# A change to a kernel

A Trainium2 kernel in Tile for eight cores. Each change is traced through the code before it is run; then its result is given, and at the end why.

## The inputs

From the reference program:

~~~python
D_MODEL = 1024
BATCH = 1
SEQ = 1024
DEPTH = 1
CHUNK = 64
HEAD_DIM = 64
SB_HEADS = 8
SB_WIDTH = SB_HEADS * HEAD_DIM
SW_Q_HEADS = 8
SW_KV_HEADS = 2
SW_GROUP = SW_Q_HEADS // SW_KV_HEADS
SW_WIDTH = SW_Q_HEADS * HEAD_DIM
SW_KV_WIDTH = SW_KV_HEADS * HEAD_DIM
WINDOW = 128
WINDOW_CHUNKS = WINDOW // CHUNK
Q_BLOCK = 128
N_BRANCH = 2
IN_WIDTH = 3 * SB_WIDTH + SW_WIDTH + 2 * SW_KV_WIDTH + N_BRANCH * D_MODEL
IN_SPLITS = (SB_WIDTH, 2 * SB_WIDTH, 3 * SB_WIDTH,
             3 * SB_WIDTH + SW_WIDTH,
             3 * SB_WIDTH + SW_WIDTH + SW_KV_WIDTH,
             3 * SB_WIDTH + SW_WIDTH + 2 * SW_KV_WIDTH,
             3 * SB_WIDTH + SW_WIDTH + 2 * SW_KV_WIDTH + D_MODEL)
PEER_HEADS = 8
PEER_NKEYS = 128
PEER_EXPERTS = PEER_NKEYS * PEER_NKEYS
PEER_QDIM = 256
PEER_HALF = PEER_QDIM // 2
PEER_TOPK = 16
PEER_BLOCK = 128
RMS_EPS = 1e-6
kernel_name = 'hybrid_sb_swa_peer_adaln_block'
_drawn_inputs = setup_float32
def setup_float32(seed: int = 0) -> dict:
    key = jax.random.key(0)
    ks = jax.random.split(key, 16)
    f32 = jnp.float32
    d = D_MODEL
    return {
        'x': jax.random.normal(ks[0], (BATCH, SEQ, d), f32),
        'c': jax.random.normal(ks[1], (BATCH, d), f32),
        'w_ada': jax.random.normal(ks[2], (DEPTH, d, 6 * d), f32) * d ** -0.5,
        'b_ada': jax.random.normal(ks[3], (DEPTH, 6 * d), f32) * 0.01,
        'norm1_g': 1.0 + 0.02 * jax.random.normal(ks[4], (DEPTH, d), f32),
        'w_in': jax.random.normal(ks[5], (DEPTH, d, IN_WIDTH), f32) * d ** -0.5,
        'sb_proj': jax.random.normal(ks[6], (DEPTH, SB_WIDTH, d), f32) * SB_WIDTH ** -0.5,
        'sw_proj': jax.random.normal(ks[7], (DEPTH, SW_WIDTH, d), f32) * SW_WIDTH ** -0.5,
        'sw_sinks': jax.random.normal(ks[8], (DEPTH, SW_Q_HEADS), f32),
        'w_out': jax.random.normal(ks[9], (DEPTH, d, d), f32) * d ** -0.5,
        'norm2_g': 1.0 + 0.02 * jax.random.normal(ks[10], (DEPTH, d), f32),
        'peer_wq': jax.random.normal(ks[11], (DEPTH, d, PEER_HEADS * PEER_QDIM), f32) * d ** -0.5,
        'peer_sub_keys': jax.random.normal(ks[12], (DEPTH, PEER_HEADS, 2, PEER_NKEYS, PEER_HALF), f32) * PEER_HALF ** -0.5,
        'peer_u': jax.random.normal(ks[13], (DEPTH, PEER_EXPERTS, d), f32) * d ** -0.5,
        'peer_v': jax.random.normal(ks[14], (DEPTH, PEER_EXPERTS, d), f32) * PEER_HEADS ** -0.5,
        'final_g': 1.0 + 0.02 * jax.random.normal(ks[15], (d,), f32),
    }
def setup_float32(seed=0):
    import zlib
    import numpy as np
    out = dict(_drawn_inputs(seed))
    spreads = {}
    factors = {'b_ada': 3.125,
     'norm1_g': 3.929,
     'sw_sinks': 187.392,
     'norm2_g': 10.487,
     'final_g': 22.541}
    for name, (base, spread) in spreads.items():
        noise = np.random.default_rng([zlib.crc32(name.encode()), seed]).standard_normal(out[name].shape)
        drawn = base * np.exp(spread * noise) if base else spread * noise
        out[name] = jnp.asarray(drawn.astype(out[name].dtype))
    for name, factor in factors.items():
        out[name] = (out[name] * factor).astype(out[name].dtype)
    return out
def setup_inputs():
    return {k: jnp.asarray(v).astype(jnp.bfloat16) for k, v in setup_float32(0).items()}
~~~

## The kernel

This version passes the check below. Parts that the changes do not touch are left out, as marked.

~~~python
from concourse import mybir
import concourse.bass as bass
BF = mybir.dt.bfloat16
H = mybir.dt.float16
F = mybir.dt.float32
FR = mybir.dt.float32r
I32 = mybir.dt.int32
A = mybir.ActivationFunctionType
O = mybir.AluOpType
X = mybir.AxisListType.X
GROUPS = [list(range(8))]
NEG = -1.0e6
# ... lines 13 to 22 left out
def kernel(tc, ins, outs):
    with tc.sbuf_pool(name="sb", bufs=1) as P, tc.psum_pool(name="ps", bufs=1) as PS:
        body(tc, ins, outs, P, PS)
def body(tc, ins, outs, P, PS, dbg=None, stop=None):
# ... lines 27 to 29 left out
    def T(shape, dt, kb, name):
        uid[0] += 1
        return P.tile(shape, dt, name=f"{name}_{uid[0]}", tag=f"{name}_{uid[0]}", offset=int(kb * KB))
    def PA(name, dt=F):
        return PS.tile([128, 1024], dt, name=name, tag="A", bufs=2)
    def PB(name, dt=F):
        return PS.tile([128, 512 if dt == F else 1024], dt, name=name, tag="B", bufs=2)
    def P1(name, tag, dt=F):
        return PS.tile([128, 512 if dt == F else 1024], dt, name=name, tag=tag, bufs=1)
# ... lines 39 to 43 left out
    ident = T([128, 128], BF, 168, "ident")
    identh = T([128, 128], H, 168.25, "identh")
    identf = T([128, 128], F, 168.5, "identf")
    sbmask = T([128, 128], BF, 169, "sbmask")
    swbias = T([128, 256], BF, 169.25, "swbias")
    iota_b = T([128, 128], BF, 169.75, "iota_b")
    modT = T([128, 8, 6], F, 170, "modT")
    smallv = T([128, 128], F, 170.25, "smallv")
    fg_b = T([128, 1024], BF, 170.75, "fg_b")
    g1_b = T([128, 1024], F, 172.75, "g1_b")
    E16 = T([16, 2, 8, 128], FR, 176.75, "E16")
    x1 = T([128, 1024], F, 184.75, "x1")
    xown = T([128, 1024], BF, 188.75, "xown")
# ... lines 57 to 61 left out
    cvec = T([128, 8], BF, 166, "cvec")
    bada = T([1, 768], BF, 0, "bada")
    gb16 = T([8, 2, 128], BF, 1.5, "gb16")
    sink1 = T([128, 1], BF, 167.75, "sink1")
    wada = T([128, 8, 768], BF, 96, "wada")
    xb = T([128, 8, 1024], BF, 80, "xb")
    wb = T([128, 8, 640], BF, 128, "wb")
    wf = T([128, 8, 640], H, 138, "wf")
    nc.sync.dma_start(out=cvec[:], in_=ins["c"][0].rearrange("(p k) -> p k", k=8))
    nc.sync.dma_start(out=bada[:], in_=ins["b_ada"][:, :])
    xv = ins["x"][0].rearrange("(a p) d -> p a d", p=128)
    wv = ins["w_ada"][0].rearrange("(p k) n -> p k n", k=8)
    for q in range(2):
        nc.sync.dma_start(out=wada[:, 4 * q:4 * q + 4, :], in_=wv[:, 4 * q:4 * q + 4, :])
    nc.sync.dma_start(out=gb16[:, 0, :], in_=ins["norm1_g"][0].rearrange("(k p) -> k p", p=128))
    nc.sync.dma_start(out=gb16[:, 1, :], in_=ins["norm2_g"][0].rearrange("(k p) -> k p", p=128))
    nc.sync.dma_start(out=sink1[:], in_=ins["sw_sinks"][0:1, 0:1].to_broadcast([128, 1]))
    for q in range(4):
        nc.sync.dma_start(out=xb[:, 2 * q:2 * q + 2, :], in_=xv[:, 2 * q:2 * q + 2, :])
    onesf = T([128, 128], F, 4, "onesf")
    zc = T([128, 128], F, 4.5, "zc")
    mf = T([128, 128], F, 5, "mf")
    iot = T([128, 128], F, 5.5, "iot")
    d0 = T([128, 256], F, 6, "d0")
    d1 = T([128, 256], F, 7, "d1")
    slopes = T([128, 8], F, 2.25, "slopes")
    slope = T([128, 1], F, 2.5, "slope")
    nhalf, phalf = smallv[:, 112:120], smallv[:, 120:128]
    g.memset(nhalf, -0.5)
    g.memset(phalf, 0.5)
    g.memset(onesf[:], 1.0)
    g.affine_select(identf[:], onesf[:], pattern=[[-1, 128]], compare_op=O.is_equal, fill=0.0, base=0, channel_multiplier=1)
    v.tensor_copy(ident[:], identf[:])
    v.tensor_copy(identh[:], identf[:])
    g.memset(zc[:], 0.0)
    g.affine_select(mf[:], zc[:], pattern=[[-1, 128]], compare_op=O.is_gt, fill=NEG, base=0, channel_multiplier=1)
    v.tensor_copy(sbmask[:], mf[:])
    g.iota(iot[:], pattern=[[1, 128]], base=0, channel_multiplier=0, allow_small_or_imprecise_dtypes=True)
    v.tensor_copy(iota_b[:], iot[:])
    for w in range(2):
        v.tensor_copy(E16[:, w, :, :], identf[0:16, 8 * w:8 * w + 8].unsqueeze(2).to_broadcast([16, 8, 128]))
    for h in range(8):
        g.memset(slopes[:, h:h + 1], -8.0 * 2.0 ** (-(h + 1)))
    nc.sync.dma_start(out=slope[:], in_=slopes[:, bass.ds(pid, 1)])
    g.iota(nidx[:], pattern=[[1, 128]], base=0, channel_multiplier=0)
    off = 0
    for a in range(8):
        n = 16 // (a + 1)
        g.iota(payl[:, off:off + n], pattern=[[1, n]], base=16 * a, channel_multiplier=0)
        off += n
    g.iota(payl[:, 42:50], pattern=[[16, 8]], base=128, channel_multiplier=0)
    with tc.high_priority(offset=-300):
        g.iota(d0[:], pattern=[[-1, 256]], base=128, channel_multiplier=1, allow_small_or_imprecise_dtypes=True)
        v.tensor_scalar(d1[:], d0[:], -1.0, None, op0=O.mult)
        v.tensor_tensor(d0[:], d0[:], d1[:], O.max)
        v.tensor_scalar(d0[:], d0[:], slope[:, 0:1], None, op0=O.mult)
        v.memset(d0[0:64, 0:64], NEG)
        v.memset(d0[0:64, 192:256], NEG)
        v.memset(d0[64:128, 0:128], NEG)
        v.tensor_copy(swbias[:], d0[:])
    csf = T([128, 8], F, 166.25, "csf")
    csh = T([128, 8], H, 166.5, "csh")
    one1 = T([1, 1], H, 166.75, "one1")
    mymod = T([128, 6], F, 167, "mymod")
    s.activation(csf[:], cvec[:], A.Silu)
    v.tensor_copy(csh[:], csf[:])
    v.memset(one1[:], 1.0)
    ps_m = PB("ps_m")
    for j in range(6):
        for k in range(8):
            pe.matmul(ps_m[:, j:j + 1], wada[:, k, j * 128:(j + 1) * 128], csh[:, k:k + 1], start=(k == 0), stop=False)
        pe.matmul(ps_m[:, j:j + 1], bada[0:1, j * 128:(j + 1) * 128], one1[:], start=False, stop=True)
    v.tensor_copy(mymod[:], ps_m[:, 0:6])
    exchange(modT[:], mymod[:], repeat="R p j -> S p R j")
    mod = modT[:].rearrange("p r j -> p (r j)")
    wi = ins["w_in"][0].rearrange("(k p) n -> p k n", p=128)
    v.tensor_copy(wb[0:1, 0, 0:1], mymod[0:1, 0:1])
    for c0, n, src in ((0, 64, pid * 64 + 1536), (64, 64, pid * 64), (128, 64, kvh * 64 + 2048), (192, 64, pid * 64 + 512),
                       (256, 64, pid * 64 + 1024), (320, 64, kvh * 64 + 2176), (384, 128, pid * 128 + 2304), (512, 128, pid * 128 + 3328)):
        nc.sync.dma_start(out=wb[:, :, c0:c0 + n], in_=wi[:, :, bass.ds(src, n)])
    urs = []
    uv = ins["peer_u"][0].rearrange("(a p) d -> p a d", p=128)
    for q in range(4):
# ... lines 145 to 150 stand in the diff
    for i in range(2):
        pe.transpose(ps_g[:, i * 8:i * 8 + 8], gb16[0:8, i, :], ident[0:8, 0:8])
    v.tensor_copy(gvec[:].rearrange("p a k -> p (a k)"), ps_g[:, 0:16])
    a1, a2 = smallv[:, 32:40], smallv[:, 40:48]
    v.scalar_tensor_tensor(a1, mod[:, 8:16], 1.0, gvec[:, 0, :], O.add, O.mult)
    v.scalar_tensor_tensor(a2, mod[:, 32:40], 1.0, gvec[:, 1, :], O.add, O.mult)
    xT = T([128, 8, 1024], BF, 112, "xT")
    jk = T([128, 1024], BF, 8, "jk")
    jk2 = T([128, 1024], BF, 10, "jk2")
    ssc = smallv[:, 0:8]
    cs16 = smallv[:, 8:24]
    rstd_c, std_c = smallv[:, 8:16], smallv[:, 16:24]
    for a in range(8):
        if a % 4 == 3:
            v.scalar_tensor_tensor(jk2[:], xb[:, a, :], 1.0, xb[:, a, :], O.mult, O.mult, accum_out=ssc[:, a:a + 1])
        else:
            s.activation(jk[:], xb[:, a, :], A.Square, accum_out=ssc[:, a:a + 1])
    for a in range(8):
        pt = P1("pt", "CD"[a % 2], BF)
        for k in range(8):
# ... lines 171 to 239 stand in the diff
        for n in range((W + 511) // 512):
            c0, c1 = n * 512, min(W, n * 512 + 512)
            pe.matmul(z[:, c0:c1], qT[:, j * 128:(j + 1) * 128], kT[1][:, c0:c1], start=True, stop=True, skip_group_check=True)
            if c1 == W:
                pe.matmul(z[:, W - 128:W], ident[:], sbmask[:], start=False, stop=True, skip_group_check=True)
        return z, W
    sinkc = smallv[:, 48:49]
    v.tensor_copy(sinkc, sink1[:])
    mx, nm, den, es = smallv[:, 56:64], smallv[:, 64:72], smallv[:, 72:80], smallv[:, 80:88]
    pw = T([128, 8, 256], H, 0, "pw")
    pT = T([128, 8, 256], H, 4, "pT")
# ... lines 251 to 258 stand in the diff
        off = 8 * KB + 512 * sum(range(j + 2, 9))
        z, W = zmm(j)
        Ls[j] = T([128, W], F, off / KB, "L")
        s.activation(Ls[j][:], z[:, 0:W], A.Softplus, scale=0.125)
    def scan(j):
        L = Ls[j]
        v.tensor_tensor_scan(L[:, ::-1], L[:, ::-1], L[:, ::-1], 0.0, O.add, O.max)
    def second(j):
        zs[j] = zmm(j)
    def weights(j):
# ... lines 269 to 275 stand in the diff
        for k in range(8):
            pe.matmul(pv[:, 0:128], xT[:, k, a * 128:(a + 1) * 128], wf[:, k, 256:384], start=(k == 0), stop=False)
        pe.matmul(pv[:, 0:128], std_r[:, a * 128:(a + 1) * 128], bias2[:, 256:384], start=False, stop=True)
        s.activation(vt[:, a, :], pv[:, 0:128], A.Copy, scale=rstd_c[:, a:a + 1])
    def window(q):
        scw = P1("scw", "CD"[q % 2])
        sv = scw[:].rearrange("p (a n) -> p a n", n=256)
        scs[q] = sv
        for b in range(2):
            a = 2 * q + b
            qb = qT[:, a * 128:(a + 1) * 128]
            if a == 0:
                pe.matmul(sv[:, b, 0:128], qb, kT[0][:, 0:128], start=True, stop=True, skip_group_check=True)
                pe.matmul(sv[:, b, 128:256], qb, kT[0][:, 0:128], start=False, stop=True, skip_group_check=True)
            else:
                pe.matmul(sv[:, b, :], qb, kT[0][:, (a - 1) * 128:(a + 1) * 128], start=(b == 0), stop=True, skip_group_check=True)
            pe.matmul(sv[:, b, :], ident[:], swbias[:], start=False, stop=True, skip_group_check=True)
    def wmax(q):
        sv = scs[q]
        if q == 0:
            v.memset(sv[:, 0, 0:128], 8 * NEG)
        hs = slice(2 * q, 2 * q + 2)
        v.tensor_reduce(mx[:, hs], sv[:, :, :], X, O.max)
        v.tensor_scalar(mx[:, hs], mx[:, hs], 0.125, sinkc, op0=O.mult, op1=O.max)
        v.tensor_scalar(nm[:, hs], mx[:, hs], -1.0, None, op0=O.mult)
    def wexp(q):
        for b in range(2):
            a = 2 * q + b
            s.activation(pw[:, a, :], scs[q][:, b, :], A.Exp, bias=nm[:, a:a + 1], scale=0.125, accum_out=den[:, a:a + 1])
    def wnorm(hf):
        hs = slice(hf * 4, hf * 4 + 4)
        s.activation(es[:, hs], nm[:, hs], A.Exp, bias=sinkc, scale=1.0)
# ... lines 308 to 314 stand in the diff
            pe.transpose(pt2[:, b * 128:(b + 1) * 128], pw[:, hf * 4 + b // 2, (b % 2) * 128:(b % 2 + 1) * 128], identh[:])
        v.tensor_copy(pT[:, hf * 4:hf * 4 + 4, :].rearrange("p a n -> p (a n)"), pt2[:])
    def turn(j):
        W = 128 * (j + 1)
# ... lines 319 to 326 stand in the diff
            pe.matmul(py[0:64, (j % 4) * 128:(j % 4 + 1) * 128], vt[:, i, 0:64], atT[:, i * 128:(i + 1) * 128], start=(i == 0), stop=(i == j))
    def outs_sw(hf, py):
        for a in range(hf * 4, hf * 4 + 4):
            o = py[64:128, (a % 4) * 128:(a % 4 + 1) * 128]
            if a > 0:
                pe.matmul(o, vt[:, a - 1, 64:128], pT[:, a, 0:128], start=True, stop=False)
            pe.matmul(o, vt[:, a, 64:128], pT[:, a, 128:256], start=(a == 0), stop=True)
# ... lines 334 to 345 stand in the diff
        for k in range(8):
            pe.transpose(pu[:, k * 128:(k + 1) * 128], urs[i // 4][:, i % 4, k * 128:(k + 1) * 128], ident[:])
        dst = UT[:, i, :, :].rearrange("p k e -> p (k e)")
        if i % 2 == 0:
# ... lines 350 to 368 stand in the diff
        window(2)
        values(4)
        first(2)
        wmax(3)
        wmax(2)
        values(3)
        first(1)
# ... lines 376 to 381 stand in the diff
        scan(1)
# ... lines 383 to 458 stand in the diff
        psm = [PA("psA"), PA("psB")]
        for n in range(2):
            r4 = slice(n * 4, n * 4 + 4)
            for i, mm in ((0, m1), (1, m2)):
                for r in range(4 * n, 4 * n + 4):
                    for q in range(4):
                        pe.matmul(psm[i][:, r * 128:(r + 1) * 128], projs[i][:, q, r * 128:(r + 1) * 128], ys[:, i, q, :], start=(q == 0), stop=(q == 3))
                v.scalar_tensor_tensor(mm[:, r4, :], gr[:, r4, i, :], 1.0, psm[i][:, n * 512:(n + 1) * 512].rearrange("p (r t) -> p r t", r=4), O.add, O.mult)
            v.tensor_tensor(mT[:, r4, :], m1[:, r4, :], m2[:, r4, :], O.add)
        ss2 = smallv[:, 88:92]
        xn2 = T([128, 1024], H, 18, "xn2")
        for n in range(2):
            cs = slice(n * 512, (n + 1) * 512)
            pso = PB("pso")
            for k in range(8):
                pe.matmul(pso[:], mT[:, k, :], wo[:, k, cs], start=(k == 0), stop=(k == 7))
# ... lines 475 to 481 stand in the diff
        g.tensor_tensor(ss2[:, 2:3], ss2[:, 2:3], smallv[:, 112:113], O.pow)
        for n in range(2):
            cs = slice(n * 512, (n + 1) * 512)
            v.tensor_scalar(xn2[:, cs], x1[:, cs], ss2[:, 2:3], None, op0=O.mult)
            ph = PB("ph", H)
            for k in range(4):
                kk = n * 4 + k
                pe.transpose(ph[:, k * 128:(k + 1) * 128], xn2[:, kk * 128:(kk + 1) * 128], identh[:])
                src = ph[:, k * 128:(k + 1) * 128]
                if k % 2 == 0:
                    v.tensor_scalar(h2h[:, kk, :], src, a2[:, kk:kk + 1], mod[:, 24 + kk:25 + kk], op0=O.mult, op1=O.add)
                else:
# ... lines 494 to 501 stand in the diff
        return
    qf = T([128, 16, 128], FR, 4, "qf")
    sc = T([128, 16, 128], F, 12, "sc")
    sci = sc[:].bitcast(I32)
    sc2 = T([128, 16, 128], F, 20, "sc2")
    tv = T([128, 8, 2, 16], F, 28, "tv")
    tvf = tv[:].rearrange("p h q a -> p (h q) a")
    for q in range(4):
        pq = PB("pq")
        for i in range(4):
            hp = q * 4 + i
            for k in range(8):
                pe.matmul(pq[:, i * 128:(i + 1) * 128], wqs[hp // 8][:, k, (hp % 8) * 128:(hp % 8 + 1) * 128], h2h[:, k, :], start=(k == 0), stop=(k == 7))
        s.copy(qf[:, q * 4:q * 4 + 4, :].rearrange("p a b -> p (a b)"), pq[:])
        psc = PB("psc")
        for i in range(4):
            hp = q * 4 + i
            pe.matmul(psc[:, i * 128:(i + 1) * 128], qf[:, hp, :], keyT[:, hp, :], start=True, stop=True)
        v.scalar_tensor_tensor(
            sci[:, q * 4:q * 4 + 4, :], psc[:].bitcast(I32).rearrange("p (a b) -> p a b", a=4), -128,
            nidx[:].unsqueeze(1).to_broadcast([128, 4, 128]), O.bitwise_and, O.bitwise_or)
        for hp in range(q * 4, q * 4 + 4):
            v.max(tvf[:, hp, 0:8], sc[:, hp, :])
            v.match_replace(sc2[:, hp, :], tvf[:, hp, 0:8], sc[:, hp, :], -1e30)
            v.max(tvf[:, hp, 8:16], sc2[:, hp, :])
    ii = T([128, 256], I32, 29, "ii")
    idxf = T([128, 8, 2, 16], F, 30, "idxf")
    v.tensor_single_scalar(ii[:], tv[:].bitcast(I32).rearrange("p h q a -> p (h q a)"), 127, O.bitwise_and)
    v.tensor_copy(idxf[:].rearrange("p h q a -> p (h q a)"), ii[:])
    cand = T([128, 8, 50], F, 4, "cand")
    cand2 = T([128, 8, 50], F, 5.75, "cand2")
    off = 0
    for a in range(8):
        n = 16 // (a + 1)
        v.tensor_tensor(cand[:, :, off:off + n], tv[:, :, 0, a:a + 1].to_broadcast([128, 8, n]), tv[:, :, 1, 0:n], O.add)
        off += n
    v.tensor_tensor(cand[:, :, 42:50], tv[:, :, 0, 8:16], tv[:, :, 1, 0:1].to_broadcast([128, 8, 8]), O.add)
    candi = cand[:].bitcast(I32)
    v.scalar_tensor_tensor(candi, candi, -256, payl[:].unsqueeze(1).to_broadcast([128, 8, 50]), O.bitwise_and, O.bitwise_or)
    bv = T([128, 8, 16], F, 7.5, "bv")
    for h in range(8):
        v.max(bv[:, h, 0:8], cand[:, h, :])
        v.match_replace(cand2[:, h, :], bv[:, h, 0:8], cand[:, h, :], -1e30)
        v.max(bv[:, h, 8:16], cand2[:, h, :])
    ex = T([128, 8, 16], F, 8, "ex")
    gd = smallv[:, 96:104]
    v.tensor_tensor(ex[:], bv[:], bv[:, :, 0:1].to_broadcast([128, 8, 16]), O.subtract)
    s.activation(ex[:], ex[:], A.Exp)
    v.tensor_reduce(gd, ex[:], X, O.add)
    v.reciprocal(gd, gd)
    ijg = T([128, 3, 128], F, 10.5, "ijg")
    v.tensor_tensor(ijg[:, 2, :].rearrange("p (h k) -> p h k", h=8), ex[:], gd.unsqueeze(2).to_broadcast([128, 8, 16]), O.mult)
    bi = T([128, 2, 128], I32, 8.5, "bi")
    rk = T([128, 2, 128], F, 9.5, "rk")
    bvi = bv[:].bitcast(I32).rearrange("p h k -> p (h k)")
    v.tensor_single_scalar(bi[:, 0, :], bvi, 0xF0, O.bitwise_and)
    v.tensor_single_scalar(bi[:, 1, :], bvi, 0x0F, O.bitwise_and)
    v.tensor_copy(rk[:], bi[:])
    sel = T([128, 16, 128], BF, 12, "sel")
    for w in range(2):
        rv = rk[:, w, :].rearrange("p (h k) -> p h k", h=8)
        for a in range(16):
            v.scalar_tensor_tensor(
                sel[:, a, :].rearrange("p (h k) -> p h k", h=8), rv, float(16 * a if w == 0 else a),
                idxf[:, :, w, a:a + 1].to_broadcast([128, 8, 16]), O.is_equal, O.mult)
        v.tensor_tensor(sel[:, 0:8, :], sel[:, 0:8, :], sel[:, 8:16, :], O.add)
        v.tensor_tensor(sel[:, 0:4, :], sel[:, 0:4, :], sel[:, 4:8, :], O.add)
        v.tensor_tensor(sel[:, 0:2, :], sel[:, 0:2, :], sel[:, 2:4, :], O.add)
        v.tensor_tensor(ijg[:, w, :], sel[:, 0, :], sel[:, 1, :], O.add)
    ijgT = T([128, 3, 128], F, 166, "ijgT")
    pij = PB("pij")
    for w in range(3):
        pe.transpose(pij[:, w * 128:(w + 1) * 128], ijg[:, w, :], identf[:])
    v.tensor_copy(ijgT[:].rearrange("p a b -> p (a b)"), pij[:, 0:384])
    Vs = [T([128, 8, 1024], BF, 64, "V"), T([128, 8, 1024], BF, 96, "V")]
    vv = ins["peer_v"][0].rearrange("(a p) d -> p a d", p=128)
    for q in range(4):
        nc.sync.dma_start(out=Vs[q // 2][:, (q % 2) * 4:(q % 2) * 4 + 4, :], in_=vv[:, q * 4:q * 4 + 4, :])
    gS = [T([128, 16, 512], H, 112, "gS"), T([128, 16, 512], H, 80, "gS")]
    grecv = [T([128, 8, 16, 64], H, 144, "grecv"), T([128, 8, 16, 64], H, 128, "grecv")]
    for hf in range(2):
        gsend = T([128, 8, 16, 64], H, 16 * hf, "gsend")
        gsv = gsend[:].rearrange("p s i t -> p (s i) t")
        for tg in range(16):
            oa = T([128, 4, 128], H, 160 + 1 * (tg % 3), "oa")
            ob = T([128, 4, 128], H, 163 + 1 * (tg % 3), "ob")
            for u in range(4):
                t = hf * 64 + tg * 4 + u
                v.tensor_scalar(oa[:, u, :], iota_b[:], ijgT[:, 0, t:t + 1], ijgT[:, 2, t:t + 1], op0=O.is_equal, op1=O.mult)
                (g if u % 2 else v).tensor_scalar(ob[:, u, :], iota_b[:], ijgT[:, 1, t:t + 1], None, op0=O.is_equal)
            pg = PB("pg1")
# ... lines 593 to 595 left out
            s.copy(dst, pg[:].rearrange("p (t n) -> p t n", t=4))
        if hf == 0:
            exchange(grecv[0][:], gsend[:], rearrange="R p S i t -> S p R i t")
    for hf in range(2):
        for e in range(0, 16, 2):
            pS = PA("pS")
# ... lines 602 to 608 left out
    def weigh(hf):
        for e in range(16):
            w = gS[hf][:, e, :].rearrange("p (r t) -> p r t", r=8)
            v.tensor_tensor(w, w, grecv[hf][:, :, e, :], O.mult)
    x2s = [T([128, 1024], F, 160, "x2")] * 2
    ofs = [T([128, 1024], BF, 164, "of")] * 2
    xgs = [T([128, 1024], F, 32, "xg")] * 2
    s3 = smallv[:, 104:112]
    oalls = [T([128, 8, 1024], BF, 40, "oall")] * 2
    def produce(hf, gq):
        ysend = T([128, 8, 2, 64], H, 8 * hf + 2 * gq, "ysend")
        yr = T([128, 8, 2, 64], H, 16 + 8 * hf + 2 * gq, "yr")
        for b in range(2):
            dt = 2 * gq + b
            pV = P1("pV", "CD"[b])
# ... lines 624 to 627 left out
            if b == 0:
                v.tensor_scalar(dst, src, mod[:, 40 + dt:41 + dt], None, op0=O.mult)
            else:
                s.activation(dst, src, A.Copy, scale=mod[:, 40 + dt:41 + dt])
        exchange(yr[:], ysend[:], rearrange="R p S k t -> S p R k t")
        return yr
    def consume(hf, gq, yr):
        hs = slice(hf * 64, hf * 64 + 64)
        cs = slice(gq * 256, (gq + 1) * 256)
        x2, of, xg, oall = x2s[hf], ofs[hf], xgs[hf], oalls[hf]
        for w in (4, 2, 1):
            v.tensor_tensor(yr[:, 0:w], yr[:, 0:w], yr[:, w:2 * w], O.add)
        po = PB("po", H)
        for b in range(2):
            pe.transpose(po[hs, b * 128:(b + 1) * 128], yr[:, 0, b, :], identh[:])
        v.tensor_tensor(x2[hs, cs], po[hs, 0:256], x1[hs, cs], O.add)
        s.activation(of[hs, cs], x2[hs, cs], A.Square, scale=1.0 / 32.0, accum_out=s3[hs, gq:gq + 1])
        v.tensor_tensor(xg[hs, cs], x2[hs, cs], fg_b[hs, cs], O.mult)
        if gq == 3:
            v.tensor_reduce(s3[hs, 4:5], s3[hs, 0:4], X, O.add)
            v.tensor_scalar(s3[hs, 4:5], s3[hs, 4:5], 1e-6, None, op0=O.add)
            g.tensor_tensor(s3[hs, 4:5], s3[hs, 4:5], smallv[hs, 112:113], O.pow)
            v.tensor_scalar(of[hs, 0:640], xg[hs, 0:640], s3[hs, 4:5], None, op0=O.mult)
# ... lines 651 to 654 left out
    with tc.manual_schedule(**ordered):
        held = None
        for hf in range(2):
            for gq in range(4):
                yr = produce(hf, gq)
                if held is not None:
                    consume(*held)
                else:
                    weigh(1)
                held = (hf, gq, yr)
        consume(*held)
~~~

## The check

Each version is built for the chip and then run in the instruction-level simulator with its race detector on. The run must end, and the outputs must be finite and agree with the reference within bounds. A version can fail by a data race, a semaphore race, a deadlock, NaN or inf, wrong values, a read of memory that it has not written, or a refusal by the build. The simulator fills memory that was never written with NaN and refuses most reads of bytes that still belong to an earlier tile. Tile gives a tile its slot at its first write; tiles of one tag take their slots in the order in which the code first writes them, while other ready work may be reordered; a deadlock over slots is found when the kernel is built. The race detector takes semaphore waits and drains, with what follows from them, as order. Queue order serves between TensorE's matmuls and transposes, except in the row-tile case below; on another engine it does not order a compute instruction's write after an earlier compute instruction's read, whatever the distance. It also counts as data races, when nothing orders them, two engines on one PSUM bank and 32-partition quadrant, reads included; two matmuls from different row tiles of one tiling mode into one bank and quadrant; and two Pool instructions in which different Q7 cores both read or both write the same 16 partitions, the cores being counted from each operand's start partition. A wait on an engine's compute instruction covers its earlier compute instructions. Most reads of SBUF or PSUM bytes last written under another tensor's name are refused, padding included.

## Change 1, to the kernel above

~~~diff
--- before.py
+++ after.py
@@ -145,6 +145,8 @@
         ur = T([128, 4, 1024], BF, (64, 72, 96, 104)[q], "ur")
         nc.sync.dma_start(out=ur[:], in_=uv[:, 4 * q:4 * q + 4, :])
         urs.append(ur)
+    kraw = T([128, 16, 128], BF, 92, "kraw")
+    nc.sync.dma_start(out=kraw[:], in_=ins["peer_sub_keys"][0].rearrange("h q n c -> n (h q) c"))
     nc.sync.dma_start(out=xown[:], in_=ins["x"][0, bass.ds(pid * 128, 128), :])
     nc.sync.dma_start(out=fg_b[:], in_=ins["final_g"][:].unsqueeze(0).to_broadcast([128, 1024]))
     ps_g = PB("ps_g", BF)
@@ -171,69 +173,85 @@
             pe.transpose(pt[:, k * 128:(k + 1) * 128], xb[:, a, k * 128:(k + 1) * 128], ident[:])
         (s.copy if a == 7 else v.tensor_copy)(xT[:, :, a * 128:(a + 1) * 128], pt[:].rearrange("p (k t) -> p k t", k=8))
     sh = T([128, 8, 2], BF, 167.25, "sh")
-    v.tensor_copy(sh[:, :, 0], mod[:, 0:8])
-    v.tensor_tensor(sh[:, :, 1], mod[:, 0:8], sh[:, :, 0], O.subtract)
     bias2 = T([2, 384], FR, 88, "bias2")
-    ps_b1, ps_b2 = PB("ps_b1"), PB("ps_b2")
-    for k in range(8):
-        v.tensor_scalar(wf[:, k, 0:256], wb[:, k, 0:256], a1[:, k:k + 1], None, op0=O.mult)
-        pe.matmul(ps_b1[0:2, 0:256], sh[:, k, :], wb[:, k, 0:256], start=(k == 0), stop=(k == 7))
-    v.tensor_copy(bias2[:, 0:256], ps_b1[0:2, 0:256])
-    for k in range(8):
-        v.tensor_scalar(wf[:, k, 256:640], wb[:, k, 256:640], a1[:, k:k + 1], None, op0=O.mult)
-        pe.matmul(ps_b2[0:2, 0:128], sh[:, k, :], wb[:, k, 256:384], start=(k == 0), stop=(k == 7))
-    v.tensor_copy(bias2[:, 256:384], ps_b2[0:2, 0:128])
-    gbias = smallv[:, 24:26]
-    ps_b3 = PB("ps_b3")
-    for j in range(2):
-        for k in range(8):
-            pe.matmul(ps_b3[:, j:j + 1], wb[:, k, 384 + 128 * j:512 + 128 * j], sh[:, k, 0:1], start=(k == 0), stop=(k == 7))
-    v.tensor_scalar(gbias, ps_b3[:, 0:2], 0.5, None, op0=O.mult)
-    v.tensor_scalar(cs16.rearrange("p (a b) -> p a b", a=2), ssc.unsqueeze(1).to_broadcast([128, 2, 8]), 1.0 / 1024.0, 1e-6, op0=O.mult, op1=O.add)
-    g.tensor_tensor(cs16, cs16, smallv[:, 112:128], O.pow)
-    ps_t = PB("ps_t")
-    pe.transpose(ps_t[0:16, 0:128], cs16, identf[:])
     row16 = T([16, 128], FR, 3, "row16")
-    v.tensor_copy(row16[:], ps_t[0:16, 0:128])
+    row8 = T([16, 128], FR, 167.5, "row8")
+    row8f = T([16, 128], F, 3.5, "row8f")
     rstd_b = T([128, 1024], F, 80, "rstd_b")
     std_r = T([2, 1024], FR, 84, "std_r")
-    for n in range(2):
-        ps_r, ps_s = P1("ps_r", "C"), P1("ps_s", "D")
-        for b in range(4):
-            bs = slice(b * 128, (b + 1) * 128)
-            pe.matmul(ps_r[:, bs], E16[:, 0, 4 * n + b, :], row16[:], start=True, stop=True)
-            pe.matmul(ps_s[:, bs], E16[:, 1, 4 * n + b, :], row16[:], start=True, stop=True)
-        s.copy(rstd_b[:, n * 512:(n + 1) * 512], ps_r[:])
-        v.tensor_copy(std_r[:, n * 512:(n + 1) * 512], ps_s[0:2, :])
-    ps_t2 = PB("ps_t2")
-    pe.transpose(ps_t2[0:8, 0:128], mod[:, 16:24], identf[:])
-    row8 = T([16, 128], FR, 167.5, "row8")
-    row8f = T([16, 128], F, 3.5, "row8f")
-    v.memset(row8f[:], 0.0)
-    v.tensor_copy(row8f[0:8, :], ps_t2[0:8, 0:128])
-    v.tensor_copy(row8[:], row8f[:])
-    for n in range(2):
-        ps_g1 = PB("ps_g1")
-        for a in range(4):
-            pe.matmul(ps_g1[:, a * 128:(a + 1) * 128], E16[:, 0, 4 * n + a, :], row8[:], start=True, stop=True)
-        s.mul(g1_b[:, n * 512:(n + 1) * 512], ps_g1[:], 0.5)
     qT = T([128, 1024], FR, 148, "qT")
     kT = [T([128, 1024], FR, 184.75, "kT"), T([128, 1024], FR, 152, "kT")]
+    gbias = smallv[:, 24:26]
+    E = mybir.EngineType
+    ordered = dict(engines={E.PE, E.DVE, E.Activation, E.Pool})
+    def main(pp, i, n):
+        for k in range(8):
+            pe.matmul(pp[:, i * 512:(i + 1) * 512], wf[:, k, i * 128:(i + 1) * 128], xT[:, k, n * 512:(n + 1) * 512], start=(k == 0), stop=False)
+    def close(pp, i, n):
+        o = pp[:, i * 512:(i + 1) * 512]
+        ns = slice(n * 512, (n + 1) * 512)
+        pe.matmul(o, bias2[:, i * 128:(i + 1) * 128], std_r[:, ns], start=False, stop=True)
+        if i == 0:
+            v.tensor_tensor(qT[:, ns], o, rstd_b[:, ns], O.mult)
+        else:
+            for b, ks in ((1, slice(64, 128)), (0, slice(0, 64))):
+                v.tensor_tensor(kT[b][ks, ns], o[ks], rstd_b[ks, ns], O.mult)
+    def spread(n):
+        ps_r, ps_s = P1("ps_r", "C"), P1("ps_s", "D")
+        for ps_, w in ((ps_s, 1), (ps_r, 0)):
+            for b in range(4):
+                pe.matmul(ps_[:, b * 128:(b + 1) * 128], E16[:, w, 4 * n + b, :], row16[:], start=True, stop=True)
+        v.tensor_copy(std_r[:, n * 512:(n + 1) * 512], ps_s[0:2, :])
+        s.copy(rstd_b[:, n * 512:(n + 1) * 512], ps_r[:])
     v.memset(kT[0][64:128, :].bitcast(F), 0.0)
     v.memset(kT[1][0:64, :].bitcast(F), 0.0)
-    for n in (1, 0):
-        pp = PA("pp")
-        for i in (1, 0):
-            o = pp[:, i * 512:(i + 1) * 512]
+    v.memset(row8f[:], 0.0)
+    with tc.manual_schedule(**ordered):
+        v.tensor_scalar(cs16.rearrange("p (a b) -> p a b", a=2), ssc.unsqueeze(1).to_broadcast([128, 2, 8]), 1.0 / 1024.0, 1e-6, op0=O.mult, op1=O.add)
+        g.tensor_tensor(cs16, cs16, smallv[:, 112:128], O.pow)
+        v.tensor_copy(sh[:, :, 0], mod[:, 0:8])
+        v.tensor_tensor(sh[:, :, 1], mod[:, 0:8], sh[:, :, 0], O.subtract)
+        ps_b1 = PB("ps_b1")
+        for k in range(8):
+            v.tensor_scalar(wf[:, k, 0:256], wb[:, k, 0:256], a1[:, k:k + 1], None, op0=O.mult)
+        for k in range(8):
+            pe.matmul(ps_b1[0:2, 0:256], sh[:, k, :], wb[:, k, 0:256], start=(k == 0), stop=(k == 7))
+        ps_t = PB("ps_t")
+        pe.transpose(ps_t[0:16, 0:128], cs16, identf[:])
+        pp1, pp0 = PA("pp1"), PA("pp0")
+        main(pp1, 1, 1)
+        v.tensor_copy(row16[:], ps_t[0:16, 0:128])
+        v.tensor_copy(bias2[:, 0:256], ps_b1[0:2, 0:256])
+        spread(1)
+        main(pp1, 0, 1)
+        spread(0)
+        close(pp1, 1, 1)
+        main(pp0, 1, 0)
+        close(pp1, 0, 1)
+        for k in range(8):
+            v.tensor_scalar(wf[:, k, 256:640], wb[:, k, 256:640], a1[:, k:k + 1], None, op0=O.mult)
+        close(pp0, 1, 0)
+        main(pp0, 0, 0)
+        close(pp0, 0, 0)
+        ps_b2 = PB("ps_b2")
+        for k in range(8):
+            pe.matmul(ps_b2[0:2, 0:128], sh[:, k, :], wb[:, k, 256:384], start=(k == 0), stop=(k == 7))
+        v.tensor_copy(bias2[:, 256:384], ps_b2[0:2, 0:128])
+    def late():
+        ps_b3 = PB("ps_b3")
+        for j in range(2):
             for k in range(8):
-                pe.matmul(o, wf[:, k, i * 128:(i + 1) * 128], xT[:, k, n * 512:(n + 1) * 512], start=(k == 0), stop=False)
-            pe.matmul(o, bias2[:, i * 128:(i + 1) * 128], std_r[:, n * 512:(n + 1) * 512], start=False, stop=True)
-            ns = slice(n * 512, (n + 1) * 512)
-            if i == 0:
-                v.tensor_tensor(qT[:, ns], o, rstd_b[:, ns], O.mult)
-            else:
-                for b, ks in ((1, slice(64, 128)), (0, slice(0, 64))):
-                    v.tensor_tensor(kT[b][ks, ns], o[ks], rstd_b[ks, ns], O.mult)
+                pe.matmul(ps_b3[:, j:j + 1], wb[:, k, 384 + 128 * j:512 + 128 * j], sh[:, k, 0:1], start=(k == 0), stop=(k == 7))
+        v.tensor_scalar(gbias, ps_b3[:, 0:2], 0.5, None, op0=O.mult)
+        ps_t2 = PB("ps_t2")
+        pe.transpose(ps_t2[0:8, 0:128], mod[:, 16:24], identf[:])
+        v.tensor_copy(row8f[0:8, :], ps_t2[0:8, 0:128])
+        v.tensor_copy(row8[:], row8f[:])
+        for n in range(2):
+            ps_g1 = PB("ps_g1")
+            for a in range(4):
+                pe.matmul(ps_g1[:, a * 128:(a + 1) * 128], E16[:, 0, 4 * n + a, :], row8[:], start=True, stop=True)
+            s.mul(g1_b[:, n * 512:(n + 1) * 512], ps_g1[:], 0.5)
     def zmm(j):
         z = PA("z")
         W = 128 * (j + 1)
@@ -251,8 +269,7 @@
     vt = T([128, 8, 128], H, 156, "vt")
     gs = T([128, 8, 2, 128], H, 158, "gs")
     gr = T([128, 8, 2, 128], H, 162, "gr")
-    yT = T([128, 1024], H, 92, "yT")
-    ybuf = T([128, 8, 128], H, 94, "ybuf")
+    yT = T([128, 1024], H, 89.5, "yT")
     UT = T([128, 16, 8, 128], BF, 32, "UT")
     Ls, zs, ats, scs = {}, {}, {}, {}
     def first(j):
@@ -269,7 +286,7 @@
         z, W = zs[j]
         L = Ls[j]
         v.scalar_tensor_tensor(L[:], z[:, 0:W], 0.125, L[:], O.mult, O.subtract)
-        ats[j] = T([128, 1024], H, 26.5 + 2 * (j % 2), "at")
+        ats[j] = T([128, W], H, (20, 19.25, 18.5, 16.75, 15.5, 13.5, 28.5, 26.5)[j], "at")
         s.activation(ats[j][:, 0:W], L[:], A.Exp)
     def values(a):
         pv = PB("pv")
@@ -308,7 +325,7 @@
         v.tensor_tensor(den[:, hs], den[:, hs], es[:, hs], O.add)
         v.reciprocal(den[:, hs], den[:, hs])
         for a in range(hf * 4, hf * 4 + 4):
-            v.tensor_scalar(pw[:, a, :], pw[:, a, :], den[:, a:a + 1], None, op0=O.mult)
+            g.tensor_scalar(pw[:, a, :], pw[:, a, :], den[:, a:a + 1], None, op0=O.mult)
     def wturn(hf):
         pt2 = PB("pt2", H)
         for b in range(8):
@@ -319,8 +336,8 @@
         pt = PB("pt", H)
         for i in range(j + 1):
             pe.transpose(pt[:, i * 128:(i + 1) * 128], ats[j][:, i * 128:(i + 1) * 128], identh[:])
-        atT = T([128, 1024], H, 184.75 + 2 * (j % 2), "atT")
-        (s.copy if j % 2 else v.tensor_copy)(atT[:, 0:W], pt[:, 0:W])
+        atT = T([128, W], H, (13.25, 12.75, 12, 10.75, 9.5, 8, 186.75, 184.75)[j], "atT")
+        (v.tensor_copy if j % 2 else s.copy)(atT[:, 0:W], pt[:, 0:W])
         return atT
     def outs_sb(j, atT, py):
         for i in range(j + 1):
@@ -334,12 +351,13 @@
     def gates(i):
         n, j = i // 2, i % 2
         pv = PB("pvg")
-        cs = slice(384 + 128 * j, 512 + 128 * j)
-        ts = slice(n * 512, (n + 1) * 512)
-        for k in range(8):
-            pe.matmul(pv[:], wf[:, k, cs], xT[:, k, ts], start=(k == 0), stop=(k == 7))
+        for k in range(8):
+            pe.matmul(pv[:], wf[:, k, 384 + 128 * j:512 + 128 * j], xT[:, k, n * 512:(n + 1) * 512], start=(k == 0), stop=(k == 7))
+        return pv
+    def gates2(i, pv):
+        n, j = i // 2, i % 2
         gt = T([128, 512], H, 136 + j, "gt")
-        v.tensor_tensor(gt[:], pv[:], rstd_b[:, ts], O.mult)
+        v.tensor_tensor(gt[:], pv[:], rstd_b[:, n * 512:(n + 1) * 512], O.mult)
         s.activation(gs[:, 4 * n:4 * n + 4, j, :], gt[:].rearrange("p (a t) -> p a t", a=4), A.Tanh, bias=gbias[:, j:j + 1], scale=0.5)
     def uturn(i, tag="C"):
         pu = P1("pu", tag, BF)
@@ -350,19 +368,18 @@
             v.tensor_copy(dst, pu[:])
         else:
             s.copy(dst, pu[:])
-    E = mybir.EngineType
-    ordered = dict(engines={E.PE, E.DVE, E.Activation, E.Pool})
+    h = {}
     with tc.manual_schedule(**ordered):
         first(7)
+        values(7)
         first(6)
         scan(7)
-        values(7)
+        values(6)
         first(5)
         scan(6)
-        values(6)
+        values(5)
         first(4)
         scan(5)
-        values(5)
         window(3)
         first(3)
         scan(4)
@@ -376,6 +393,8 @@
         scan(3)
         values(2)
         first(0)
+        wexp(3)
+        wexp(2)
         scan(2)
         second(7)
         values(1)
@@ -383,76 +402,87 @@
         second(6)
         values(0)
         weights(7)
-        wexp(3)
-        wexp(2)
         scan(0)
+        late()
         window(1)
         window(0)
-        gates(0)
+        g0 = gates(0)
         weights(6)
         wmax(1)
+        wexp(1)
+        second(5)
+        gates2(0, g0)
+        h[7] = turn(7)
+        weights(5)
         wmax(0)
+        wexp(0)
+        g1 = gates(1)
         wnorm(1)
-        for j in range(7, -1, -1):
-            if j % 4 == 3:
-                py = P1("py", "D") if j == 3 else None
-            if j == 6:
-                wturn(1)
-            if j == 5:
-                wturn(0)
-                py = P1("py", "D")
-                outs_sb(7, held[7], py)
-                outs_sb(6, held[6], py)
-                outs_sw(1, py)
-            if j == 7:
-                held = {}
-            if j > 1:
-                second(j - 2)
-            held[j] = turn(j)
-            if j == 7:
-                wexp(1)
-                wexp(0)
-                wnorm(0)
-            if j > 1:
-                weights(j - 2)
-            if 5 <= j:
-                gates(8 - j)
-            elif j > 0:
-                uturn(4 - j)
-            if j < 6:
-                outs_sb(j, held[j], py)
-            if j == 3:
-                outs_sw(0, py)
-            if j % 4 == 0:
-                s.copy(yT[:, j * 128:(j + 4) * 128], py[:])
+        second(4)
+        h[6] = turn(6)
+        gates2(1, g1)
+        wnorm(0)
+        weights(4)
+        py = P1("py", "D")
+        outs_sb(7, h[7], py)
+        g2 = gates(2)
+        second(3)
+        h[5] = turn(5)
+        weights(3)
+        outs_sb(6, h[6], py)
+        gates2(2, g2)
+        second(2)
+        h[4] = turn(4)
+        weights(2)
+        outs_sb(5, h[5], py)
+        g3 = gates(3)
+        second(1)
+        wturn(1)
+        weights(1)
+        outs_sb(4, h[4], py)
+        second(0)
+        gates2(3, g3)
         exchange(gr[:], gs[:], rearrange="R p S j t -> S p R j t")
+        weights(0)
+        outs_sw(1, py)
+        s.copy(yT[:, 512:1024], py[:])
+        h[3] = turn(3)
+        uturn(0)
+        h[2] = turn(2)
+        uturn(1)
+        wturn(0)
+        py = P1("py", "D")
+        outs_sb(3, h[3], py)
+        uturn(2)
+        h[1] = turn(1)
+        outs_sb(2, h[2], py)
+        h[0] = turn(0)
+        outs_sw(0, py)
+        uturn(3)
+        outs_sb(1, h[1], py)
+        outs_sb(0, h[0], py)
+        s.copy(yT[:, 0:512], py[:])
+        ybuf = T([128, 8, 128], H, 184.75, "ybuf")
         exchange(ybuf[:], yT[:].rearrange("p (a t) -> p a t", t=128), rearrange="R p S t -> S p R t")
-        for i in range(4, 9):
+        for i in range(4, 12):
             uturn(i, "CD"[i % 2])
     projs = [T([128, 4, 1024], BF, 128, "projs"), T([128, 4, 1024], BF, 176.75, "projs")]
     wo = T([128, 8, 1024], BF, 112, "wo")
     for i, n in enumerate(("sb_proj", "sw_proj")):
         nc.sync.dma_start(out=projs[i][:], in_=ins[n][0].rearrange("(q p) n -> p q n", p=128))
     nc.sync.dma_start(out=wo[:], in_=ins["w_out"][0].rearrange("(k p) n -> p k n", p=128))
-    kraw = T([128, 16, 128], BF, 144, "kraw")
-    nc.sync.dma_start(out=kraw[:], in_=ins["peer_sub_keys"][0].rearrange("h q n c -> n (h q) c"))
     wqs = [T([128, 8, 1024], BF, 64, "wq"), T([128, 8, 1024], BF, 96, "wq")]
     wqv = ins["peer_wq"][0].rearrange("(k p) n -> p k n", p=128)
-    v.tensor_copy(wqs[0][0:1, 0, 0:1], ybuf[0:1, 0, 0:1])
+    for q in range(4):
+        v.tensor_copy(wqs[q // 2][0:1, 0, (q % 2) * 512:(q % 2) * 512 + 1], ybuf[0:1, 0, 0:1])
     for q in range(4):
         nc.sync.dma_start(out=wqs[q // 2][:, :, (q % 2) * 512:(q % 2 + 1) * 512], in_=wqv[:, :, q * 512:(q + 1) * 512])
-    keyT = T([128, 16, 128], FR, 148, "keyT")
-    for q in range(2):
-        pk = P1("pk", "C", BF)
-        for i in range(8):
-            pe.transpose(pk[:, i * 128:(i + 1) * 128], kraw[:, q * 8 + i, :], ident[:])
-        s.copy(keyT[:, q * 8:q * 8 + 8, :].rearrange("p a b -> p (a b)"), pk[:])
     with tc.manual_schedule(**ordered):
         ys = T([128, 2, 4, 128], H, 84, "ys")
         for i in range(2):
             yv = ybuf[64 * i:64 * i + 64].rearrange("p (q b) t -> p b q t", b=2)
             v.tensor_copy(ys[0:64, i], yv[:, 0])
-            s.copy(ys[64:128, i], yv[:, 1])
+            v.tensor_copy(ys[64:128, i], yv[:, 1])
         m1 = T([128, 8, 128], F, 8, "m1")
         m2 = T([128, 8, 128], F, 12, "m2")
         mT = T([128, 8, 128], H, 16, "mT")
@@ -475,7 +505,7 @@
             v.tensor_tensor(x1[:, cs], pso[:], g1_b[:, cs], O.mult)
             v.tensor_tensor(x1[:, cs], x1[:, cs], xown[:, cs], O.add)
             s.activation(xn2[:, cs], x1[:, cs], A.Square, scale=1.0 / 32.0, accum_out=ss2[:, n:n + 1])
-        for i in range(9, 13):
+        for i in (12, 13):
             uturn(i, "CD"[i % 2])
         h2h = T([128, 8, 128], H, 156, "h2h")
         v.scalar_tensor_tensor(ss2[:, 2:3], ss2[:, 0:1], 1e-6, ss2[:, 1:2], O.add, O.add)
@@ -494,8 +524,14 @@
                     s.activation(h2h[:, kk, :], src, A.Identity, bias=mod[:, 24 + kk:25 + kk], scale=a2[:, kk:kk + 1])
     every = T([128, 8, 8, 128], H, 128, "every")
     exchange(every[:], h2h[:], repeat="R p k t -> S p R k t")
-    for i in range(13, 16):
+    for i in (14, 15):
         uturn(i, "CD"[i % 2])
+    keyT = T([128, 16, 128], FR, 148, "keyT")
+    for q in range(2):
+        pk = P1("pk", "C", BF)
+        for i in range(8):
+            pe.transpose(pk[:, i * 128:(i + 1) * 128], kraw[:, q * 8 + i, :], ident[:])
+        s.copy(keyT[:, q * 8:q * 8 + 8, :].rearrange("p a b -> p (a b)"), pk[:])
     if stop == "x1":
         for n_, t_ in (("d_x1", x1), ("d_q", qT), ("d_k", kT), ("d_gr", gr), ("d_yb", ybuf)):
             dbg(n_, t_)
~~~

### Trace

1. Hunks in order.
   - `kraw` (16*128*2 = 4 KiB) moves from offset 144 to 92 and loads early on the sync queue.
   - The projection prologue becomes a `manual_schedule` block. It uses `sh`, `bias2`, `row16`, `row8`, `row8f`, `rstd_b`, `std_r` and PSUM tags A, B, C, D. The gate bias and the `row8f`/`row8`/`g1_b` chain move into `late()`.
   - `yT` goes to 89.5. `ybuf` goes to 184.75.
   - `ats` and `atT` get exact widths and per-j offsets.
   - The `pw` scaling in `wnorm` moves to Pool.
   - `gates` is split into `gates` and `gates2`.
   - In the attention block, `wexp(3)` and `wexp(2)` move before `scan(2)`, and `late()` is called after `scan(0)`. The turns are unrolled.
   - `uturn` indices are regrouped, `wqs` is touched four times, the `ys` copy moves from ACT to DVE, and `keyT` is built after `every`.

2. `kraw` at 92..96 KiB lies inside `xb` (80..96), whose Square and transpose reads stand later in the text. Does the DMA overwrite `xb`? A tile's release depends on all its accessors, and `xb` takes its slot first because its loads are earlier. The printed before-version already needs this rule: `row8` at 167.5..168 is written in the text before `v.tensor_copy(sinkc, sink1[:])` reads `sink1` at 167.75. So `kraw` waits for the last `xb` read. Those reads need only loads issued earlier and the small vectors, so nothing circles back.

3. Prologue block. Tag B gives `ps_b1` and `ps_t` two slots. `ps_b2` comes after both are drained by the `bias2` and `row16` copies. `pp1` and `pp0` take the two A slots. `spread(1)` fills the D and C banks and drains them by DVE and ACT; `spread(0)` reuses them. `close(pp1, 1, 1)` reads `std_r` and `rstd_b` columns 512..1023, both written by `spread(1)`. `bias2[:, 0:256]` is written before the closes. `wf` columns 0:256 are scaled before `main`. Each producer precedes its reader.

4. `L` offsets, in KiB: L7 8..12, L6 12..15.5, L5 15.5..18.5, L4 18.5..21, L3 21..23, L2 23..24.5, L1 24.5..25.5, L0 25.5..26. `ats`: j=7 26.5..28.5, j=6 28.5..30.25, j=5 13.5..15 (inside L6), j=4 15.5..16.75 and j=3 16.75..17.75 (L5), j=2 18.5..19.25, j=1 19.25..19.75, j=0 20..20.25 (L4). The order weights(7), 6, 5, 4, ... frees L6 before weights(5), L5 before weights(4) and L4 before weights(2). These fit.

5. `atT`: j=7 184.75..186.75 and j=6 186.75..188.5 lie in `kT[0]`, whose last reads are `window(1)` and `window(0)`, before `turn(7)`. j=5 8..9.5, j=4 9.5..10.75 and j=3 10.75..11.75 lie in L7. j=2 12..12.75, j=1 12.75..13.25 and j=0 13.25..13.5 lie in L6 and stop where `ats[5]` begins. `ybuf` replaces `atT[7]` after `outs_sb(7, ...)`, and `x1` is written only after `ys` has read `ybuf`. `yT` 89.5..91.5 starts at the end of `bias2` (88 + 1.5) and ends before `kraw`.

6. Moved `wexp(3)`: it writes `pw[:, a, :]` for a = 6, 7. `pw = T([128, 8, 256], H, 0, "pw")` is 4096 bytes, so 0..4 KiB. Which tiles there are still live? `row16` at 3..3.5 is last read in `spread(0)`, so it is free. `row8f = T([16, 128], F, 3.5, "row8f")` covers 3.5..4 KiB. It is written by `v.memset(row8f[:], 0.0)` before the prologue block. It is then written and read again by `v.tensor_copy(row8f[0:8, :], ps_t2[0:8, 0:128])` and `v.tensor_copy(row8[:], row8f[:])`, both in `late()`.
   Before the change those lines stood ahead of the attention block and ahead of every `wexp`.

7. Therefore the first write of `pw`, in `wexp(3)` on ACT, cannot get its bytes until `late()` has read `row8f`. Can `late()` run while ACT stands at `wexp(3)`? The block has `engines={E.PE, E.DVE, E.Activation, E.Pool}`, so ACT keeps the written order: ..., `first(0)` Softplus, `wexp(3)`, `wexp(2)`, `values(1)`, `values(0)`, the `weights(7)` Exp.

8. Trace of tag B (two slots) from there:
   - `values(2)` is drained before `wexp(3)`, as is `values(3)`.
   - `values(1)` matmuls fill one slot. Its drain `s.activation(vt[:, a, :], ...)` is behind `wexp(3)`.
   - `values(0)` fills the other. Its drain is also behind `wexp(3)`.
   - `late()` asks for `ps_b3 = PB("ps_b3")`. No slot is free until the `values(1)` drain.
   - `ps_t2` follows `ps_b3` on TensorE and in tag order, and the `row8f` copy reads `ps_t2`.
   
   The cycle is: `wexp(3)` waits for the release of `row8f`; that waits for `row8[:]` from `row8f`; that waits for `ps_t2`, behind `ps_b3`; that waits for the drain of `values(1)`; that stands behind `wexp(3)` on ACT. No instruction outside the block can break it.

9. Could the allocator instead let `pw` take the bytes while `row8f` lives? Likely not: the `row8`/`sink1` case of step 2 could then have destroyed the sink in the version that passes. The body of the ordering context is not printed, but its engine set names all four engines in the cycle.

10. Remaining places.
   - `g.tensor_scalar(pw...)` has SBUF operands and an SBUF scalar, so it is legal on Pool.
   - Tag B in the turns: `g1` is held while `turn(6)` uses the other slot, then `gates2(1, g1)` frees it. `g2` and `g3` behave alike.
   - Tag A: after `weights(6)`, each `second` finds the slot freed by an earlier `weights`.
   - `wqs[1]` (96..112) now has a DVE touch in the text before `uturn(12)` to `uturn(15)` read `urs[3]` at 104. It stands outside the ordered blocks, so it may be deferred until that release. Whether the scheduler does this across the following block is not shown, and it would be a later trouble of the same kind.
   - The `late()` reads of `sh` (167.25), `wb` and `E16` meet no new owner. `projs[1]`, which covers `E16`, comes later.

11. Weighing: the cycle of steps 7 and 8 needs no particular timing, being fixed by the order of ACT and TensorE, the two tag B slots and the 3.5..4 KiB overlap. It would be met while slots are assigned, before any value or race check. Data races and wrong values would matter only if it did not exist. The forecast is a deadlock over slots found by the build.

Verdict before the run: it deadlocks (chance of passing: 7 in 100).

### Result

The version deadlocked.

~~~text
concourse.bass_interp.DeadlockException: Deadlock detected!
Tile projs_91_1105 (needed by I-1108, InstDMACopy from kernel.py::472) is waiting for a slot of tag 'projs_91' (without tag= or offset=, a tile's tag is its name) of pool 'sb' (bufs=1); live tiles on the bytes of that tag's free slots: wb_23_124.
Tile projs_92_1106 (needed by I-1109, InstDMACopy from kernel.py::472) is waiting for a slot of tag 'projs_92' (without tag= or offset=, a tile's tag is its name) of pool 'sb' (bufs=1); live tiles on the bytes of that tag's free slots: E16_11_110.
Tile wo_93_1107 (needed by I-1110, InstDMACopy from kernel.py::473) is waiting for a slot of tag 'wo_93' (without tag= or offset=, a tile's tag is its name) of pool 'sb' (bufs=1); live tiles on the bytes of that tag's free slots: xT_42_282.
Tile pw_55_501 (needed by I-641, InstActivation from kernel.py::321) is waiting for a slot of tag 'pw_55' (without tag= or offset=, a tile's tag is its name) of pool 'sb' (bufs=1); live tiles on the bytes of that tag's free slots: row8f_49_377.
Tile ps_b3_681 (needed by I-682, InstMatmult from kernel.py::244) is waiting for a slot of tag 'B' of pool 'ps' (bufs=2); all of that tag's slots are held by pv_650, pv_666.
If the tiles on a line above must be live at the same time, raise bufs= for their tag or give some of them another tag.
If tiles on the same bytes must be live at the same time, give one of them other bytes, for example with offset= or a larger ring window.
Core 0, ins I-642, InstActivation from kernel.py::321 deadlocked waiting for instruction I-641, InstActivation from kernel.py::321 to start in instruction I-642
Core 0, ins I-643, InstActivation from kernel.py::321 deadlocked waiting for instruction I-642, InstActivation from kernel.py::321 to start in instruction I-643
Core 0, ins I-660, InstActivation from kernel.py::296 deadlocked waiting for instruction I-644, InstActivation from kernel.py::321 to start in instruction I-660
[cut]
~~~

## Trying a fix

Steps 6 to 8 found it: the message's `pw_55` (I-641) waits on live `row8f_49`, and `ps_b3_681` on tag B slots held by `pv_650` and `pv_666`. `row8f` needs bytes outside `pw`; 4..4.5 KiB has `onesf` before and `pT` after.

~~~diff
--- before.py
+++ after.py
@@ -177,5 +177,5 @@
     row16 = T([16, 128], FR, 3, "row16")
     row8 = T([16, 128], FR, 167.5, "row8")
-    row8f = T([16, 128], F, 3.5, "row8f")
+    row8f = T([16, 128], F, 4, "row8f")
     rstd_b = T([128, 1024], F, 80, "rstd_b")
     std_r = T([2, 1024], FR, 84, "std_r")
~~~

`pw` no longer meets `row8f`, so the ACT drains of `values(1)` and `values(0)` can run and free tag B for `late()`. `onesf` is last read for `identf`, and `pT` is first written in `wturn(1)`, well after `late()`. The main risk is a hidden second fault: the DVE touch of `wqs[1]` stands before `uturn(12)` to `uturn(15)`, and it must be deferred across an ordered block. Chance of passing: 72 in 100.

The patched version deadlocked.

~~~text
concourse.bass_interp.DeadlockException: Deadlock detected!
Tile V_119_1630 (needed by I-1632, InstDMACopy from kernel.py::615) is waiting for a slot of tag 'V_119' (without tag= or offset=, a tile's tag is its name) of pool 'sb' (bufs=1); live tiles on the bytes of that tag's free slots: wq_94_1111.
Tile wq_95_1112 (needed by I-1115, InstTensorCopy from kernel.py::477) is waiting for a slot of tag 'wq_95' (without tag= or offset=, a tile's tag is its name) of pool 'sb' (bufs=1); live tiles on the bytes of that tag's free slots: ur_40_270.
Tile x1_12_111 (needed by I-1213, InstTensorTensor from kernel.py::505) is waiting for a slot of tag 'x1_12' (without tag= or offset=, a tile's tag is its name) of pool 'sb' (bufs=1); live tiles on the bytes of that tag's free slots: ybuf_90_1019.
[cut]
~~~

### A second try, on top of the first

The first fault is gone: neither `pw` nor `ps_b3` is named, and another that it hid shows. `wq_95` is `wqs[1]` (96..112 KiB); its DVE touch, I-1115, waits on `ur_40`, `urs[3]` at 104..112, whose readers are `uturn(12)` to `uturn(15)`. That touch also reads `ybuf`, so `ybuf_90` (184.75..186.75) stays live and `x1_12` at 184.75 waits for it in I-1213. In the ordered block the `x1` write stands before the DVE drain of `uturn(12)`, which closes the cycle. Step 10 saw the late touch but not its `ybuf` read. `V_119` only waits behind `wq_94`. The loop over four touches set this off. Touches of `wqs[0]` need only `urs[0]` and `urs[1]`, already turned; the two for `wqs[1]` must go.

~~~diff
--- before.py
+++ after.py
@@ -474,6 +474,6 @@
     wqs = [T([128, 8, 1024], BF, 64, "wq"), T([128, 8, 1024], BF, 96, "wq")]
     wqv = ins["peer_wq"][0].rearrange("(k p) n -> p k n", p=128)
-    for q in range(4):
-        v.tensor_copy(wqs[q // 2][0:1, 0, (q % 2) * 512:(q % 2) * 512 + 1], ybuf[0:1, 0, 0:1])
+    for q in range(2):
+        v.tensor_copy(wqs[0][0:1, 0, q * 512:q * 512 + 1], ybuf[0:1, 0, 0:1])
     for q in range(4):
         nc.sync.dma_start(out=wqs[q // 2][:, :, (q % 2) * 512:(q % 2 + 1) * 512], in_=wqv[:, :, q * 512:(q + 1) * 512])
~~~

`ybuf` is now read only by two touches whose bytes are free after `uturn(7)` and by the `ys` copies, all possible before the `x1` write. `wqs[1]` is first written by its DMA, which waits for `uturn(15)` on the sync queue, as in the kernel before the change, and `ybuf` no longer hangs on it. What remains is a third fault in unprinted lines or a race that neither deadlock let the run reach. Chance of passing: 83 in 100.

The patched version passed the check.

The run confirms both repairs together; the patched version was not run on a chip. It cures both faults and gives up the two touches of `wqs[1]`. The only order it adds is that of the tiles on 4..4.5 KiB: `onesf`, then `row8f`, then `pT`. The second try leaves out a link: the DVE drain of `uturn(12)` does not read `urs[3]`. It frees the one tag C slot for `uturn(14)`, whose transposes do. "must go" is too strong: moved after `uturn(15)` and reading something other than `ybuf`, they would close no printed cycle. The first forecast's "must be deferred" is no way out: a deferred touch still keeps `ybuf` live before the `x1` write.

## Why change 1 failed

Two rules decide the case. By the text of the check, a tile gets its slot at its first write; by the message, that write waits while a live tile holds the bytes. Inside `manual_schedule` an engine named in `engines=` keeps the written order. In the kernel before change 1 the offsets of `pw` and `row8f` were the same, but the whole `row8f` chain stood ahead of every `wexp`.

The second fault rests on a further rule: a tile stays live until all its accessors have run, and an instruction that waits for bytes for its output has not yet read its inputs. A touch outside the ordered block therefore ties two tiles together. It cannot write until the old owner of its output bytes is released, and it keeps its source live meanwhile. If a write in an ordered block waits for the source's release, and a reader of the old owner needs something that stands behind that write, no scheduling of the touch helps. Here the `x1` write waits for `ybuf`. The transposes of `uturn(14)`, after the block, need the tag C slot that the drain of `uturn(12)` frees, and on DVE that drain stands behind the `x1` write. Before the change the only touch wrote `wqs[0]`, over `urs[0]` and `urs[1]`, and `wqs[1]` was first written by a DMA that does not read `ybuf`.

On a chip. The build stops while the instructions are being ordered, so no program exists and nothing reaches a chip.

The trace in hindsight. The forecast was right. Steps 6 to 8 decided it, and the message confirmed them. Some details are false, and none carries the forecast. Step 1 says that the prologue block uses `row8` and `row8f`, but the memset of `row8f` stands before it and every other use is in `late()`, as step 6 says. Step 9 speaks of all four engines in the cycle, but it runs over Activation, DVE and TensorE; Pool is only in the engine set.

The offsets of `L`, `ats` and `atT` recount as given. Steps 7 and 9 rested on `manual_schedule`, whose body is not printed; the chain from I-641 through I-642 and I-643, with I-660 behind I-644, bears out that Activation kept its order.

Step 10 pointed at the right place, the touch of `wqs[1]` ahead of `uturn(12)` to `uturn(15)`, and the first try's run showed a deadlock there. Its way out, deferring the touch until `urs[3]` is released, does not exist: the touch also reads `ybuf`. Step 5 asks only that `ys` has read `ybuf` before `x1` is written, and leaves out the touches. The patched version has neither cycle.

To carry over. When a manually ordered block delays the last reader of a fixed-offset tile, or advances the first write of a tile on the same bytes, list what that reader needs, PSUM slots included. Check that no link of that chain waits, on its own engine or through others, for the new tile's first write. For a touch outside the block, check also what its source tile keeps waiting while the touch waits for its own bytes.
